# A change to a kernel

A Trainium2 kernel in Tile for eight cores. Each change is traced through the code before it is run; then its result is given, and at the end why.

## The inputs

From the reference program:

~~~python
D_MODEL = 1024
BATCH = 1
SEQ = 256
DEPTH = 1
DEC_BATCH = 1
DEC_SEQ = 256
PAST_LEN = 128
N_MOD = 6
D_SGU = D_MODEL
CHUNK = 128
SGU_HEADS = D_SGU // 128
SGU_HEAD_DIM = D_SGU // SGU_HEADS
D_POOL = D_MODEL
POOL_WINDOWS = (2, 4, 8, 16)
POOL_GROUPS = len(POOL_WINDOWS)
POOL_GROUP_DIM = D_POOL // POOL_GROUPS
N_BRANCH = 2
D_IN = 2 * D_SGU + D_POOL + N_BRANCH * D_MODEL
N_GROUPS = 4
EXPERTS_PER_GROUP = 8
N_EXPERTS = N_GROUPS * EXPERTS_PER_GROUP
TOP_K = 2
D_EXPERT = D_MODEL // 2
EXPERT_BLOCK = 128
ALPHA = (2.0 * DEPTH) ** 0.25
BETA = (8.0 * DEPTH) ** -0.25
LN_EPS = 1e-5
kernel_name = "hybrid_sgu_pool_hmoe_encoder"
_drawn_inputs = setup_float32
def setup_float32(seed: int = 0) -> dict:
    key = jax.random.key(0)
    ks = jax.random.split(key, 32)
    def nrm(k, shape, scale):
        return jax.random.normal(k, shape, jnp.float32) * scale
    L, D = DEPTH, D_MODEL
    return {
        "x_prompt": nrm(ks[0], (BATCH, SEQ, D), 1.0),
        "x_sample": nrm(ks[1], (DEC_BATCH, DEC_SEQ, D), 1.0),
        "c_prompt": nrm(ks[2], (BATCH, D), 1.0),
        "c_sample": nrm(ks[3], (DEC_BATCH, D), 1.0),
        "w_mod": nrm(ks[4], (L, D, N_MOD * D), 0.5 * D ** -0.5),
        "b_mod": nrm(ks[5], (L, N_MOD * D), 0.01),
        "w_in": nrm(ks[6], (L, D, D_IN), D ** -0.5),
        "b_in": nrm(ks[7], (L, D_IN), 0.01),
        "w_spatial": nrm(ks[8], (L, SGU_HEADS, CHUNK, CHUNK), CHUNK ** -0.5),
        "b_spatial": 1.0 + nrm(ks[9], (L, SGU_HEADS, CHUNK), 0.1),
        "sgu_g": 1.0 + nrm(ks[10], (L, D_SGU), 0.05),
        "sgu_b": nrm(ks[11], (L, D_SGU), 0.01),
        "w_pool": nrm(ks[12], (L, POOL_GROUPS, POOL_GROUP_DIM, POOL_GROUP_DIM), POOL_GROUP_DIM ** -0.5),
        "pool_scale": 1.0 + nrm(ks[13], (L, D_POOL), 0.05),
        "w_branch_a": nrm(ks[14], (L, D_SGU, D), D_SGU ** -0.5),
        "w_branch_b": nrm(ks[15], (L, D_POOL, D), D_POOL ** -0.5),
        "w_out": nrm(ks[16], (L, D, D), BETA * D ** -0.5),
        "ln1_g": 1.0 + nrm(ks[17], (L, D), 0.05),
        "ln1_b": nrm(ks[18], (L, D), 0.01),
        "w_router_group": nrm(ks[19], (L, D, N_GROUPS), D ** -0.5),
        "b_router_group": nrm(ks[20], (L, N_GROUPS), 0.01),
        "w_router_expert": nrm(ks[21], (L, D, N_EXPERTS), D ** -0.5),
        "b_router_expert": nrm(ks[22], (L, N_EXPERTS), 0.01),
        "w_exp_gate": nrm(ks[23], (L, N_EXPERTS, D, D_EXPERT), D ** -0.5),
        "w_exp_up": nrm(ks[24], (L, N_EXPERTS, D, D_EXPERT), D ** -0.5),
        "w_exp_down": nrm(ks[25], (L, N_EXPERTS, D_EXPERT, D), BETA * D_EXPERT ** -0.5),
        "ln2_g": 1.0 + nrm(ks[26], (L, D), 0.05),
        "ln2_b": nrm(ks[27], (L, D), 0.01),
    }
def setup_float32(seed=0):
    import zlib
    import numpy as np
    out = dict(_drawn_inputs(seed))
    spreads = {}
    factors = {'b_mod': 8.0,
     'b_in': 8.0,
     'b_spatial': 8.0,
     'sgu_g': 22.994,
     'sgu_b': 64.0,
     'pool_scale': 8.0,
     'ln1_b': 5.219,
     'b_router_group': 57.491,
     'b_router_expert': 51.264,
     'ln2_b': 6.241}
    for name, (base, spread) in spreads.items():
        noise = np.random.default_rng([zlib.crc32(name.encode()), seed]).standard_normal(out[name].shape)
        drawn = base * np.exp(spread * noise) if base else spread * noise
        out[name] = __import__('jax').numpy.asarray(drawn.astype(out[name].dtype))
    for name, factor in factors.items():
        out[name] = (out[name] * factor).astype(out[name].dtype)
    return out
def setup_inputs():
    return {k: jnp.asarray(v).astype(jnp.bfloat16) for k, v in setup_float32(0).items()}
~~~

## The kernel

This version passes the check below. Parts that the changes do not touch are left out, as marked.

~~~python
import numpy as np
import ml_dtypes
import concourse.bass as bass
from concourse import mybir
BF = mybir.dt.bfloat16
F32 = mybir.dt.float32
U32 = mybir.dt.uint32
I32 = mybir.dt.int32
ALU = mybir.AluOpType
ACT = mybir.ActivationFunctionType
AX = mybir.AxisListType
GROUPS = [list(range(8))]
ALL = ("core_a", "core_b", "hbm")
ALPHA = 2.0 ** 0.25
EPS = 1e-5
CAP = 128
SLOTS = 4 * CAP
NMIN = 32
def input_shard_spec():
    return {
        "x_prompt": (None, ALL, None),
        "x_sample": (None, ALL, None),
        "c_prompt": (None, ALL),
        "c_sample": (None, ALL),
        "w_mod": (None, ALL, None),
        "w_spatial": (None, ALL, None, None),
        "b_spatial": (None, ALL, None),
        "sgu_g": (None, ALL),
        "sgu_b": (None, ALL),
        "w_branch_a": (None, None, ALL),
        "w_branch_b": (None, None, ALL),
    }
def _consts():
    p = np.arange(128)
    ident = np.eye(128, dtype=np.float32)
# ... lines 36 to 38 left out
    c1 = np.concatenate([ident, pair, tri, onesh], axis=1).astype(ml_dtypes.bfloat16)
    mt = np.zeros((4, 256, 256), np.float32)
    for gi, w in enumerate((2, 4, 8, 16)):
# ... lines 42 to 48 left out
def kernel(tc, ins, outs):
    nc = tc.nc
    PE, DVE, AC, POOL, SP = nc.tensor, nc.vector, nc.scalar, nc.gpsimd, nc.sync
# ... lines 52 to 57 left out
    with es:
        es.enter_context(tc.manual_schedule(engines={
            mybir.EngineType.PE, mybir.EngineType.DVE, mybir.EngineType.Activation, mybir.EngineType.Pool, mybir.EngineType.SP}))
        sb = es.enter_context(tc.tile_pool(name="sb", bufs=1))
        psp = es.enter_context(tc.tile_pool(name="ps", bufs=1, space=bass.MemoryType.PSUM))
        SHARE = dict(
            xs2="R2x", hT="R3", mT="P2",
            xrec="A", frec="A", dall="C", xg="C", fs="C", aall="D", oh="D", y="D",
            wmod="WM", h2all="WM", win="W2", orec="W2", wout="WO", wlast="WO",
            wpl="P1", h2T="P1", wpT="P2", stm="P2", tA="R", r1="R", r2="R", tB="R2", h2f="R2",
            wbb="R3", iota_s="R3", wba="R4", x1="R4", wpb="R5", wrow="R5", xn="S1", h2b="S1",
            dT="S3", mg="S3", zp="S4", aT="S4", xs="S2", o="S2",
        )
        def T(shape, dt=F32, name=None):
            return sb.tile(list(shape), dt, name=name, tag=SHARE.get(name, name))
        def PS(name, dt=F32, shape=None, tag="ps", bufs=8):
            return psp.tile(shape or ([128, 512] if dt == F32 else [128, 1024]), dt, name=name, tag=tag, bufs=bufs)
        F16 = mybir.dt.float16
        cT = T([128, 2], BF, "cT")
        xt = T([128, 512], BF, "xt")
        c1 = T([128, 512], BF, "c1")
        wmod = T([128, 6144], BF, "wmod")
        ones1 = T([1, 128], BF, "ones1")
# ... lines 81 to 84 left out
        SP.dma_start(out=cT[:, 0:1], in_=ins["c_prompt"].rearrange("o p -> p o"))
        SP.dma_start(out=cT[:, 1:2], in_=ins["c_sample"].rearrange("o p -> p o"))
# ... lines 87 to 89 left out
        AC.dma_start(out=c1[:], in_=c1_d[:, :])
# ... lines 91 to 94 left out
        winv = ins["w_in"][0].rearrange("(k p) (m c) -> m p k c", p=128, m=5)
        def load_win(m, n=4):
            w = 8 // n
            return [SP.dma_start(out=win[:, m, w * i : w * i + w], in_=winv[m][:, w * i : w * i + w, bass.ds(pid * 128, 128)]) for i in range(n)]
        rows = T([64, 128], BF, "rows")
        SP.dma_start(out=rows[0:48, :], in_=ins["b_mod"][0].rearrange("(a b) -> a b", b=128))
        SP.dma_start(out=rows[48:53, :], in_=ins["b_in"][0].rearrange("(m c) -> m c", m=5)[:, bass.ds(pid * 128, 128)])
        SP.dma_start(out=rows[53:61, :], in_=ins["pool_scale"][0].rearrange("(a b) -> a b", b=128))
        rv = T([1, 384], BF, "rv")
        SP.dma_start(out=rv[:, 256:384], in_=ins["b_spatial"][0])
        SP.dma_start(out=rv[:, 0:128], in_=ins["b_in"][0:1, bass.ds(1024 + pid * 128, 128)])
        SP.dma_start(out=rv[:, 128:256], in_=ins["b_in"][0:1, bass.ds(2048 + pid * 128, 128)])
# ... lines 107 to 112 left out
        wout = T([128, 8, 1024], BF, "wout")
        lnp = T([128, 4, 512], BF, "lnp")
        wrg = T([128, 2, 16], BF, "wrg")
        wre = T([128, 2, 128], BF, "wre")
        rbr = T([1, 36], BF, "rbr")
        wg, wu, wd = [], [], []
        for e in range(4):
            wg.append(T([128, 2, 4, 512], BF, f"wg{e}")[:])
            if e < 3:
                wu.append(T([128, 2, 4, 512], BF, f"wu{e}")[:])
                wd.append(T([128, 4, 1024], BF, f"wd{e}")[:])
        def later_loads_1():
            r = load_win(0) + load_win(3) + load_win(4)
            SP.dma_start(out=mt[:], in_=mt_d[bass.ds(pid // 2, 1)].rearrange("g p a t -> p (g a) t"))
            SP.dma_start(out=wsp[:], in_=ins["w_spatial"][0, 0])
            SP.dma_start(out=sgb[:, 0], in_=ins["sgu_g"][0:1, :].broadcast_to([128, 128]))
            SP.dma_start(out=sgb[:, 1], in_=ins["sgu_b"][0:1, :].broadcast_to([128, 128]))
            for i in range(8):
                SP.dma_start(out=wmod[:, 2048 + 512 * i : 2560 + 512 * i], in_=ins["w_mod"][0, :, 2048 + 512 * i : 2560 + 512 * i])
            for g in range(4):
                SP.dma_start(out=wpl[:, g], in_=ins["w_pool"][0, g].rearrange("(a p) c -> p a c", p=128))
            for w_, nm in ((wbb, "w_branch_b"), (wba, "w_branch_a")):
                for i in range(4):
                    SP.dma_start(out=w_[:, 2 * i : 2 * i + 2], in_=ins[nm][0].rearrange("(k p) c -> p k c", p=128)[:, 2 * i : 2 * i + 2])
            SP.dma_start(out=wrg[:], in_=ins["w_router_group"][0].rearrange("(h p j) c -> p h (j c)", p=128, j=4))
            SP.dma_start(out=wre[:], in_=ins["w_router_expert"][0].rearrange("(h p j) c -> p h (j c)", p=128, j=4))
            SP.dma_start(out=rbr[:, 0:4], in_=ins["b_router_group"][0:1, :])
            SP.dma_start(out=rbr[:, 4:36], in_=ins["b_router_expert"][0:1, :])
            for k in range(8):
                for c in range(2):
                    SP.dma_start(out=wout[:, k, c * 512 : c * 512 + 512], in_=ins["w_out"][0, k * 128 : (k + 1) * 128, c * 512 : c * 512 + 512])
            for i, nm in enumerate(("ln1_g", "ln1_b", "ln2_g", "ln2_b")):
                for h in range(2):
                    SP.dma_start(out=lnp[h * 64 : (h + 1) * 64, i], in_=ins[nm][0:1, h * 512 : (h + 1) * 512].broadcast_to([64, 512]))
            for e in range(4):
                load_gu(wg[e], "w_exp_gate", e)
                if e < 3:
                    load_gu(wu[e], "w_exp_up", e)
                    load_dn(wd[e], e)
            return r
        def load_gu(t_, nm, e):
            v = ins[nm][0][bass.ds(pid + 8 * e, 1)].rearrange("e (h p j) f -> p (e h) (j f)", p=128, j=4)
            tv = t_.rearrange("p h j f -> p h (j f)")
            for h in range(2):
                for a in range(0, 2048, 512):
                    SP.dma_start(out=tv[:, h, a : a + 512], in_=v[:, h, a : a + 512])
        def load_dn(t_, e):
            v = ins["w_exp_down"][0][bass.ds(pid + 8 * e, 1)].rearrange("e (p c) f -> p (e c f)", c=4)
            tv = t_.rearrange("p c f -> p (c f)")
            for a in range(0, 4096, 512):
                SP.dma_start(out=tv[:, a : a + 512], in_=v[:, a : a + 512])
        xrec = T([128, 2, 8, 8, 32], BF, "xrec")
        mod1_rec = T([128, 8, 32], F32, "mod1_rec")
# ... lines 166 to 172 left out
        cc = es1.enter_context(
            tc.collective(replica_groups=GROUPS, shared_outs=[t[:] for t in recs], sems=len(recs) + 1, stream="c1"))
        X_X, X_M1, X_M2, X_V, X_D, X_A, X_MG, X_X2 = range(8)
        def allgather(cc, i, dst, src):
            inc = cc.remote_dma_broadcast_einops(dst, src, remote_sem=cc.sems[i], repeat="R p f -> S p R f")
            cc.wait_inc(cc.sems[i], inc, acquire=[dst])
        def alltoall(cc, i, dst, src):
            inc = cc.remote_dma_broadcast_einops(dst, src, remote_sem=cc.sems[i], rearrange="R p S f -> S p R f")
            cc.wait_inc(cc.sems[i], inc, acquire=[dst])
        ident = c1[:, 0:128]
        tri = c1[:, 256:384]
# ... lines 184 to 192 left out
        sg = [T([128, 4, CAP], BF, f"sg{i}") for i in range(2)]
# ... lines 194 to 197 left out
        mhalf = T([128, 4], F32, "mhalf")
# ... lines 199 to 205 left out
        iota8t = T([128, 8], F32, "iota8t")
        POOL.iota(iota8t[:], pattern=[[1, 8]], base=0, channel_multiplier=0, allow_small_or_imprecise_dtypes=True)
        iota8 = iota8t[:]
        iota_e = T([128, 4], F32, "iota_e")
        POOL.iota(iota_e[:], pattern=[[CAP, 4]], base=1, channel_multiplier=0, allow_small_or_imprecise_dtypes=True)
        iota_s = T([128, SLOTS], F16, "iota_sx")
        POOL.iota(iota_s[:], pattern=[[1, SLOTS]], base=0, channel_multiplier=0, allow_small_or_imprecise_dtypes=True)
        def warm(n):
            pz = PS("pz")
            for i in range(n):
                PE.matmul(pz[:], ident, c1[:], start=True, stop=True)
        nm_ = T([128, 1], F32, "nm_")
        def nmean2():
            return nm_[:]
        def pair_stats(src, nm, between=None):
            pm = PS(nm + "_pm")
            PE.matmul(pm[:, 0:2], ones1f[:], epsr[:], start=True, stop=False)
            st = T([128, 6], F32, nm + "_st")
            DVE.bn_stats(out=st[:], in_=src)
            mv = T([128, 2], F32, nm + "_mv")
            DVE.bn_aggr(out=mv[:], in_=st[:])
            PE.matmul(pm[:, 0:2], pairf[:], mv[:], start=False, stop=True)
            if between is not None:
                between()
            mean = T([128, 2], F32, nm + "_mean")
            DVE.tensor_copy(out=mean[:], in_=pm[:, 0:2])
            dm = T([128, 1], F32, nm + "_dm")
            DVE.tensor_tensor(out=dm[:], in0=mv[:, 0:1], in1=mean[:, 0:1], op=ALU.subtract)
            var = T([128, 1], F32, nm + "_var")
            DVE.scalar_tensor_tensor(out=var[:], in0=dm[:], scalar=dm[:], in1=mean[:, 1:2], op0=ALU.mult, op1=ALU.add)
            rstd = T([128, 1], F32, nm + "_rstd")
            POOL.tensor_tensor(out=rstd[:], in0=var[:], in1=mhalf[:, 0:1], op=ALU.pow)
            if between is not None:
                DVE.tensor_scalar(out=nm_[:], in0=mean[:, 0:1], scalar1=-1.0, scalar2=None, op0=ALU.mult)
            return mean[:, 0:1], rstd[:]
        th = T([128, 2], F32, "th")
        AC.activation(th[:], cT[:], ACT.Tanh, scale=0.5)
        sc_f = T([128, 2], F32, "sc_f")
        silc = T([128, 2], BF, "silc")
        DVE.scalar_tensor_tensor(out=sc_f[:], in0=th[:], scalar=1.0, in1=cT[:], op0=ALU.add, op1=ALU.mult)
        DVE.tensor_scalar(out=silc[:], in0=sc_f[:], scalar1=0.5, scalar2=None, op0=ALU.mult)
        AC.copy(pairf[:], c1[:, 128:256])
        pm1 = PS("mod1_ps")
        for m in range(16):
            PE.matmul(pm1[:, 2 * m : 2 * m + 2], wmod[:, m * 128 : (m + 1) * 128], silc[:], start=True, stop=True)
        mean0, rstd0 = pair_stats(xt[:], "l0")
        part1 = T([128, 32], F32, "part1")
        AC.copy(part1[:], pm1[:, 0:32])
        allgather(cc, X_M1, mod1_rec[:], part1[:])
        xn = T([128, 512], BF, "xn")
        DVE.tensor_scalar(out=xn[:], in0=xt[:], scalar1=mean0, scalar2=rstd0, op0=ALU.subtract, op1=ALU.mult)
# ... lines 257 to 262 left out
        DVE.tensor_copy(out=xnT[:].rearrange("p s c t -> p c s t"), in_=pxt[:, 0:512].rearrange("p (c s t) -> p c s t", c=8, s=2))
        col = T([128, 61], F32, "col")
        p1 = AC.copy(col[:], pcol[:, 0:61])
        for d in load_win(1, 2) + load_win(2, 2):
            tc.add_manual_dep(d.ins, p1.ins.name, mybir.DependencyInfo(mybir.DependencyClass.Sync, mybir.DependencyReason.DATA), reason="order")
# ... lines 268 to 270 left out
        DVE.tensor_reduce(out=mod1f[:].rearrange("p a b -> p (a b)"), in_=mod1_rec[:].rearrange("p r c -> p c r"), axis=AX.X, op=ALU.add)
# ... lines 272 to 283 left out
        DVE.tensor_copy(out=identf[:], in_=ident)
        DVE.tensor_copy(out=ident16[:], in_=c1[0:64, 0:64])
        for d in later_loads_1():
            tc.add_manual_dep(d.ins, last.ins.name, mybir.DependencyInfo(mybir.DependencyClass.Sync, mybir.DependencyReason.DATA), reason="order")
# ... lines 288 to 306 left out
        gt = T([128, 2, 512], BF, "gt")
        def proj(m):
            ps = PS("pug")
            for s in range(2):
                for k in range(8):
                    PE.matmul(ps[:, s * 256 : (s + 1) * 256], win[:, m, k], xrec[:, s, :, 2 * (k % 4) + k // 4, :], start=(k == 0), stop=(k == 7))
            if m == 0:
                AC.activation(uT[:], ps[:], ACT.Gelu_apprx_tanh, bias=col[:, 48:49])
            else:
                AC.activation(gt[:, m - 3], ps[:], ACT.Tanh, bias=bcol[:, m - 3 : m - 2], scale=0.5)
# ... lines 317 to 322 left out
        DVE.tensor_copy(out=dT[:], in_=pd[:])
# ... lines 324 to 327 left out
        DVE.tensor_copy(out=wsT[:], in_=pws[:, 0:128])
# ... lines 329 to 337 left out
        DVE.tensor_reduce(out=mu[:], in_=vr[:, :, :, 0].rearrange("p r t -> p t r"), axis=AX.X, op=ALU.add)
        DVE.tensor_scalar(out=mu[:], in0=mu[:], scalar1=0.125, scalar2=None, op0=ALU.mult)
        dmu = T([128, 8, 4], F32, "dmu")
        DVE.tensor_tensor(out=dmu[:], in0=vr[:, :, :, 0], in1=mu[:].unsqueeze(1).broadcast_to([128, 8, 4]), op=ALU.subtract)
        DVE.tensor_tensor(out=dmu[:], in0=dmu[:], in1=dmu[:], op=ALU.mult)
        DVE.tensor_tensor(out=dmu[:], in0=dmu[:], in1=vr[:, :, :, 1], op=ALU.add)
        rs = T([128, 4], F32, "rs")
        DVE.tensor_reduce(out=rs[:], in_=dmu[:].rearrange("p r t -> p t r"), axis=AX.X, op=ALU.add)
        DVE.tensor_scalar(out=rs[:], in0=rs[:], scalar1=0.125, scalar2=EPS, op0=ALU.mult, op1=ALU.add)
        POOL.tensor_tensor(out=rs[:], in0=rs[:], in1=mhalf[:], op=ALU.pow)
# ... lines 348 to 351 left out
        DVE.tensor_tensor(out=vln[:], in0=vln[:], in1=sgb[:, 0].unsqueeze(1).broadcast_to([128, 4, 128]), op=ALU.mult)
        DVE.tensor_tensor(out=vln[:], in0=vln[:], in1=sgb[:, 1].unsqueeze(1).broadcast_to([128, 4, 128]), op=ALU.add)
# ... lines 354 to 358 left out
        DVE.tensor_tensor(out=aT[:], in0=pmx[:], in1=uT[:], op=ALU.mult)
# ... lines 360 to 382 left out
        DVE.scalar_tensor_tensor(out=tB[:], in0=gt[:, 1], scalar=1.0, in1=pB[:], op0=ALU.add, op1=ALU.mult)
        mod2f = T([128, 32, 2], F32, "mod2f")
        DVE.tensor_reduce(out=mod2f[:].rearrange("p a b -> p (a b)"), in_=mod2_rec[:].rearrange("p r c -> p c r"), axis=AX.X, op=ALU.add)
        DVE.tensor_tensor(out=mod2f[:], in0=mod2f[:], in1=col[:, 16:48].unsqueeze(2).broadcast_to([128, 32, 2]), op=ALU.add)
        mod2 = T([128, 32, 2], BF, "mod2")
        DVE.tensor_scalar(out=mod2[:, 0:8], in0=mod2f[:, 0:8], scalar1=0.5, scalar2=None, op0=ALU.mult)
        DVE.tensor_copy(out=mod2[:, 8:32], in_=mod2f[:, 8:32])
        DVE.tensor_scalar(out=mod2[:, 16:24], in0=mod2f[:, 16:24], scalar1=1.0, scalar2=None, op0=ALU.add)
        modb = T([128, 4, 512], BF, "modb")
        def bc_mod(i):
            pb = PS("pmb")
            for j in range(4):
                for c in range(4):
                    h, q = c // 2, c % 2
                    PE.matmul(pb[c * 32 : c * 32 + 32, j * 128 : (j + 1) * 128], mod2[:, i * 8 + h * 4 + j, q : q + 1].broadcast_to([128, 32]), ident,
                              start=True, stop=True, tile_position=(0, 32 * c))
            AC.copy(modb[:, i], pb[:])
# ... lines 400 to 403 left out
        DVE.scalar_tensor_tensor(out=tA[:], in0=gt[:, 0], scalar=1.0, in1=pA[:], op0=ALU.add, op1=ALU.mult)
        mg = T([128, 8, 2, 32], BF, "mg")
        DVE.tensor_tensor(out=mg[:].rearrange("p r s t -> p s r t"), in0=tA[:].rearrange("p (s r t) -> p s r t", s=2, r=8),
                          in1=tB[:].rearrange("p (s r t) -> p s r t", s=2, r=8), op=ALU.add)
        alltoall(cc, X_MG, mrec[:], mg[:].rearrange("p r s t -> p r (s t)"))
        es1.close()
        for i in range(4):
            bc_mod(i)
        pt = PS("pt")
        for k in range(8):
            for h in range(2):
                PE.matmul(pt[h * 64 : (h + 1) * 64, :], mrec[:, k], wout[:, k, h * 512 : (h + 1) * 512], start=(k == 0), stop=(k == 7),
                          tile_position=(0, 64 * h))
        wlast = T([128, 2, 4096], BF, "wlast")
        wu.append(wlast[:, 0].rearrange("p (h j f) -> p h j f", h=2, j=4))
        wd.append(wlast[:, 1].rearrange("p (c f) -> p c f", c=4))
        load_gu(wu[3], "w_exp_up", 3)
        load_dn(wd[3], 3)
        h2all = T([128, 8, 512], BF, "h2all")
        grec = T([128, 8, 32], F32, "grec")
        frec = T([128, 8, 512], BF, "frec")
        orec = T([128, 8, 512], BF, "orec")
        es2 = contextlib.ExitStack()
        cc = es2.enter_context(
            tc.collective(replica_groups=GROUPS, shared_outs=[t[:] for t in (h2all, grec, frec, orec)], sems=4, stream="c2"))
        wr = T([128, 8, 36], BF, "wr")
        AC.copy(wr[:, :, 0:4], wrg[:].rearrange("p h (j c) -> p (h j) c", j=4))
        AC.copy(wr[:, :, 4:36], wre[:].rearrange("p h (j c) -> p (h j) c", j=4))
        pmt = [PS("pmt", BF), PS("pmt", BF)]
        mT = T([128, 2, 4, 128], BF, "mT")
        pbc = PS("pbc")
        BC = T([128, 2, 36], F32, "BC")
        for i in range(2):
            mv_ = modb[:, 2 - i].rearrange("p (m j) -> p j m", j=4)
            for j in range(4):
                PE.transpose(pmt[i][:, j * 128 : (j + 1) * 128], mv_[:, j], ident)
            AC.copy(mT[:, i].rearrange("p j t -> p (j t)"), pmt[i][:, 0:512])
        def router_consts():
            for i in range(2):
                for d in range(2):
                    PE.matmul(pbc[d * 64 : (d + 1) * 64, i * 36 : (i + 1) * 36], (ones1 if i else zeros1)[:, 0:64], rbr[:], start=True, stop=False, tile_position=(0, 64 * d))
                for k in range(8):
                    for d in range(2):
                        PE.matmul(pbc[d * 64 : (d + 1) * 64, i * 36 : (i + 1) * 36], mT[:, i, k % 4, (k // 4) * 64 : (k // 4) * 64 + 64], wr[:, k], start=False, stop=(k == 7),
                                  tile_position=(0, 64 * d))
            AC.copy(BC[:].rearrange("p i c -> p (i c)"), pbc[:, 0:72])
            AC.activation(actw[:], ones1[:], ACT.Exp)
        r1 = T([128, 512], F32, "r1")
        DVE.tensor_tensor(out=r1[:], in0=pt[:], in1=modb[:, 0], op=ALU.mult)
        DVE.scalar_tensor_tensor(out=r1[:], in0=xt[:], scalar=ALPHA, in1=r1[:], op0=ALU.mult, op1=ALU.add)
        mean1, rstd1 = pair_stats(r1[:], "l1")
        router_consts()
        x1 = T([128, 512], F32, "x1")
        DVE.scalar_tensor_tensor(out=x1[:], in0=r1[:], scalar=mean1, in1=lnp[:, 0], op0=ALU.subtract, op1=ALU.mult)
        DVE.scalar_tensor_tensor(out=x1[:], in0=x1[:], scalar=rstd1, in1=lnp[:, 1], op0=ALU.mult, op1=ALU.add)
        xs2 = T([128, 512], F32, "xs2")
        mean2, rstd2 = pair_stats(x1[:], "l2", lambda: DVE.tensor_tensor(out=xs2[:], in0=x1[:], in1=modb[:, 2], op=ALU.mult))
        pht = PS("pht")
        xv = xs2[:].rearrange("p (m j) -> p j m", j=4)
        hT = T([128, 2, 4, 128], BF, "hT")
        for j in range(4):
            PE.transpose(pht[:, j * 128 : (j + 1) * 128], xv[:, j], identf[:])
        for q in range(2):
            AC.copy(hT[:, 0, 2 * q : 2 * q + 2].rearrange("p j t -> p (j t)"), pht[:, q * 256 : (q + 1) * 256])
            DVE.tensor_tensor(out=hT[:, 1, 2 * q : 2 * q + 2].rearrange("p j t -> p (j t)"), in0=pht[:, q * 256 : (q + 1) * 256],
                              in1=hT[:, 0, 2 * q : 2 * q + 2].rearrange("p j t -> p (j t)"), op=ALU.subtract)
        pl = PS("pl")
        n = 0
        for j in range(4):
            for i in range(2):
                for h in range(2):
                    for d in range(2):
                        PE.matmul(pl[d * 64 : (d + 1) * 64, 0:36], hT[:, i, j, h * 64 : (h + 1) * 64], wr[:, h * 4 + j], start=(n == 0), stop=(n == 15),
                                  tile_position=(0, 64 * d))
                    n += 1
        h2f = T([128, 512], F32, "h2f")
        DVE.scalar_tensor_tensor(out=h2f[:], in0=modb[:, 2], scalar=nmean2(), in1=xs2[:], op0=ALU.mult, op1=ALU.add)
        h2b = T([128, 512], BF, "h2b")
        DVE.scalar_tensor_tensor(out=h2b[:], in0=h2f[:], scalar=rstd2, in1=modb[:, 1], op0=ALU.mult, op1=ALU.add)
        allgather(cc, 0, h2all[:], h2b[:])
        L = T([128, 36], F32, "L")
        DVE.scalar_tensor_tensor(out=L[:], in0=BC[:, 0], scalar=nmean2(), in1=pl[:, 0:36], op0=ALU.mult, op1=ALU.add)
        DVE.scalar_tensor_tensor(out=L[:], in0=L[:], scalar=rstd2, in1=BC[:, 1], op0=ALU.mult, op1=ALU.add)
        DVE.tensor_copy(out=lgp[:, 0:4], in_=L[:, 0:4])
        gm8 = T([128, 8], F32, "gm8")
        DVE.max(out=gm8[:], in_=lgp[:])
        gix = T([128, 8], U32, "gix")
        DVE.max_index(out=gix[:], in_max=gm8[:], in_values=lgp[:])
        gixf = T([128, 1], F32, "gixf")
        DVE.tensor_copy(out=gixf[:], in_=gix[:, 0:1])
        gmask = T([128, 4], F32, "gmask")
        DVE.tensor_scalar(out=gmask[:], in0=iota8[:, 0:4], scalar1=gixf[:], scalar2=None, op0=ALU.is_equal)
        ngm = T([128, 1], F32, "ngm")
        DVE.tensor_scalar(out=ngm[:], in0=gm8[:, 0:1], scalar1=-1.0, scalar2=None, op0=ALU.mult)
# ... lines 498 to 501 left out
        DVE.tensor_tensor(out=les[:], in0=L[:, 4:36].rearrange("p (g e) -> p g e", g=4), in1=gmask[:].unsqueeze(2).broadcast_to([128, 4, 8]), op=ALU.mult)
        lsel = T([128, 8], F32, "lsel")
        DVE.tensor_reduce(out=lsel[:], in_=les[:].rearrange("p g e -> p e g"), axis=AX.X, op=ALU.add)
        t8 = T([128, 8], F32, "t8")
        DVE.max(out=t8[:], in_=lsel[:])
        tix = T([128, 8], U32, "tix")
        DVE.max_index(out=tix[:], in_max=t8[:], in_values=lsel[:])
        tixf = T([128, 2], F32, "tixf")
        DVE.tensor_copy(out=tixf[:], in_=tix[:, 0:2])
        dlt = T([128, 1], F32, "dlt")
        DVE.tensor_tensor(out=dlt[:], in0=t8[:, 1:2], in1=t8[:, 0:1], op=ALU.subtract)
        e1 = T([128, 1], F32, "e1")
        AC.activation(e1[:], dlt[:], ACT.Exp)
        AC.activation(actw[:], ones1[:], ACT.Silu)
        den = T([128, 1], F32, "den")
        DVE.scalar_tensor_tensor(out=den[:], in0=e1[:], scalar=1.0, in1=gsum[:], op0=ALU.add, op1=ALU.mult)
        w01 = T([128, 2], F32, "w01")
        DVE.reciprocal(out=w01[:, 0:1], in_=den[:])
        DVE.tensor_tensor(out=w01[:, 1:2], in0=w01[:, 0:1], in1=e1[:], op=ALU.mult)
        g8a = T([128, 8], F32, "g8a")
        DVE.tensor_scalar(out=g8a[:], in0=iota8, scalar1=tixf[:, 0:1], scalar2=w01[:, 0:1], op0=ALU.is_equal, op1=ALU.mult)
        g8b = T([128, 8], F32, "g8b")
        DVE.tensor_scalar(out=g8b[:], in0=iota8, scalar1=tixf[:, 1:2], scalar2=w01[:, 1:2], op0=ALU.is_equal, op1=ALU.mult)
        DVE.tensor_tensor(out=g8a[:], in0=g8a[:], in1=g8b[:], op=ALU.add)
        G = T([128, 4, 8], F32, "G")
        DVE.tensor_tensor(out=G[:], in0=gmask[:].unsqueeze(2).broadcast_to([128, 4, 8]), in1=g8a[:].unsqueeze(1).broadcast_to([128, 4, 8]), op=ALU.mult)
        allgather(cc, 1, grec[:], G[:].rearrange("p g e -> p (g e)"))
        mine = T([128, 8, 4], F32, "mine")
        DVE.tensor_copy(out=mine[:], in_=grec[:].rearrange("p r (g e) -> p r g e", g=4)[:, :, :, bass.ds(pid, 1)].rearrange("p r g e -> p r (g e)"))
        msk = T([128, 8, 4], F32, "msk")
        DVE.tensor_scalar(out=msk[:], in0=mine[:], scalar1=0.0, scalar2=None, op0=ALU.is_gt)
        mskb = T([128, 8, 4], BF, "mskb")
        DVE.tensor_copy(out=mskb[:], in_=msk[:])
        warm(14)
        pp = PS("pp")
        PE.matmul(pp[:, 0:36], onesh, z32[:], start=True, stop=False)
        for r in range(8):
            PE.matmul(pp[:, 4 * (r + 1) : 36], onesh, mskb[:, r].unsqueeze(1).broadcast_to([128, 8 - r, 4]), start=False, stop=False)
        PE.matmul(pp[:, 0:32], tri, mskb[:].rearrange("p r e -> p (r e)"), start=False, stop=True)
        cnt = T([128, 5], F32, "cnt")
        cnti = T([1, 8], I32, "cnti")
        DVE.tensor_scalar(out=cnti[:, 0:4], in0=pp[0:1, 32:36], scalar1=float(NMIN), scalar2=float(CAP), op0=ALU.max, op1=ALU.min)
        mk = T([128, 8, 4], F32, "mk")
        DVE.scalar_tensor_tensor(out=mk[:], in0=pp[:, 0:32].rearrange("p (r e) -> p r e", e=4), scalar=float(CAP), in1=msk[:], op0=ALU.is_lt, op1=ALU.mult)
        sl = T([128, 8, 4], F32, "sl")
        DVE.tensor_tensor(out=sl[:], in0=pp[:, 0:32].rearrange("p (r e) -> p r e", e=4), in1=iota_e[:].unsqueeze(1).broadcast_to([128, 8, 4]), op=ALU.add)
        DVE.tensor_tensor(out=sl[:], in0=sl[:], in1=mk[:], op=ALU.mult)
        slot = T([128, 8], F32, "slot")
        DVE.tensor_reduce(out=slot[:], in_=sl[:], axis=AX.X, op=ALU.add)
        DVE.tensor_scalar(out=slot[:], in0=slot[:], scalar1=-1.0, scalar2=None, op0=ALU.add)
        ppS = T([128, 32], F32, "ppS")
        AC.copy(ppS[:], pp[:, 0:32])
        oh = T([128, 8, SLOTS], BF, "oh")
        for r in range(8):
            DVE.tensor_scalar(out=oh[:, r], in0=iota_s[:], scalar1=slot[:, r : r + 1], scalar2=None, op0=ALU.is_equal)
        wtok = T([128, 8], F32, "wtok")
        DVE.tensor_reduce(out=wtok[:], in_=mine[:], axis=AX.X, op=ALU.add)
        warm(4)
        srs = {}
        for eng in (PE, AC):
            srs[eng] = []
            for e in range(4):
                nv = eng.value_load(cnti[0:1, e : e + 1], min_val=NMIN, max_val=CAP)
                sr = eng.shape_register(e)
                eng.move_shape([sr], [[(1, nv)] if eng is PE else [(1, nv), (CAP, 4)]])
                srs[eng].append(sr)
        h2v = h2all[:].rearrange("p r (m j) -> p r j m", j=4)
        xg = T([128, 8, SLOTS], BF, "xg")
        for j in range(4):
            pg = [PS("pg0"), PS("pg1")]
            for r in range(8):
                for h in range(2):
                    PE.matmul(pg[h][:], h2v[h * 64 : (h + 1) * 64, r, j], oh[h * 64 : (h + 1) * 64, r], start=(r == 0), stop=(r == 7))
            DVE.tensor_copy(out=xg[:, j], in_=pg[0][:])
            AC.copy(xg[:, 4 + j], pg[1][:])
        slot16 = T([128, 8], F16, "slot16")
        DVE.tensor_copy(out=slot16[:], in_=slot[:])
        whl = T([128, 2, 8], BF, "whl")
        DVE.tensor_copy(out=whl[:, 0], in_=wtok[:])
        DVE.tensor_tensor(out=whl[:, 1], in0=wtok[:], in1=whl[:, 0], op=ALU.subtract)
        stm = T([128, 4, 512], BF, "stm")
        def scatter_mat():
            psl = PS("psl")
            pwt = PS("pwt")
            for r in range(8):
                PE.matmul(psl[:, r * 64 : (r + 1) * 64], slot16[0:64, r : r + 1].broadcast_to([64, 128]), ident16[:], start=True, stop=True)
            for r in range(8):
                for i in range(2):
                    PE.matmul(pwt[:, r * 64 : (r + 1) * 64], whl[0:64, i, r : r + 1].broadcast_to([64, 128]), c1[0:64, 0:64], start=(i == 0), stop=(i == 1))
            wrow = T([128, 512], F32, "wrow")
            AC.copy(wrow[:], pwt[:])
            for e in range(4):
                DVE.scalar_tensor_tensor(out=stm[:, e], in0=psl[:], scalar=iota_p[:, e : e + 1], in1=wrow[:], op0=ALU.is_equal, op1=ALU.mult)
        y = T([128, 4, 1024], BF, "y")
        hids = {}
        hid = [T([128, 4, CAP], BF, f"hid{i}") for i in range(2)]
        def gate_up(e):
            sr, sa = srs[PE][e], srs[AC][e]
            pgt, put = PS("pgt"), PS("put")
# ... lines 601 to 610 left out
            hids[e] = hid[e % 2]
        def down(e):
            for n in range(2):
                py = PS("py")
                for f in range(4):
                    PE.matmul(py[0:CAP, :], hids[e][:, f], wd[e][:, f, n * 512 : (n + 1) * 512], start=(f == 0), stop=(f == 3))
                if n == 0:
                    DVE.tensor_copy(out=y[:, e, 0:512], in_=py[0:CAP, :])
                else:
                    AC.copy(y[:, e, 512:1024], py[0:CAP, :])
# ... lines 621 to 628 left out
        fs = T([128, 8, 512], BF, "fs")
        pfs = {}
        def scatter(s, es_):
            if s not in pfs:
                pfs[s] = PS("pf")
            for e in es_:
                for h in range(2):
                    PE.matmul(pfs[s][h * 64 : (h + 1) * 64, :], stm[:, e, s * 64 : (s + 1) * 64], y[:, e, h * 512 : (h + 1) * 512], start=(e == 0), stop=(e == 3),
                              tile_position=(0, 64 * h))
            if es_[-1] == 3:
                if s % 2 == 0:
                    DVE.tensor_copy(out=fs[:, s], in_=pfs[s][:])
                else:
                    AC.copy(fs[:, s], pfs[s][:])
        for s in range(6):
            scatter(s, [0, 1, 2])
        down(3)
        for s in range(6):
            scatter(s, [3])
        for s in range(6, 8):
            scatter(s, [0, 1, 2, 3])
        alltoall(cc, 2, frec[:], fs[:])
        pF = PS("pF")
        for r in range(8):
            PE.matmul(pF[:], ident, frec[:, r], start=(r == 0), stop=(r == 7))
        r2 = T([128, 512], F32, "r2")
        DVE.tensor_tensor(out=r2[:], in0=pF[:], in1=modb[:, 3], op=ALU.mult)
        DVE.scalar_tensor_tensor(out=r2[:], in0=x1[:], scalar=ALPHA, in1=r2[:], op0=ALU.mult, op1=ALU.add)
        mean3, rstd3 = pair_stats(r2[:], "l3")
        DVE.scalar_tensor_tensor(out=r2[:], in0=r2[:], scalar=mean3, in1=lnp[:, 2], op0=ALU.subtract, op1=ALU.mult)
        o = T([128, 512], BF, "o")
        DVE.scalar_tensor_tensor(out=o[:], in0=r2[:], scalar=rstd3, in1=lnp[:, 3], op0=ALU.mult, op1=ALU.add)
        allgather(cc, 3, orec[:], o[:])
        es2.close()
        for s in range(2):
            for h in range(2):
                eng = SP if h == 0 else AC
                eng.dma_start(out=outs[s][0].rearrange("(r t) d -> t r d", t=32)[:, :, h * 512 : (h + 1) * 512],
                              in_=orec[h * 64 + s * 32 : h * 64 + s * 32 + 32])
~~~

## The check

Each version is built for the chip and then run in the instruction-level simulator with its race detector on. The run must end, and the outputs must be finite and agree with the reference within bounds. A version can fail by a data race, a semaphore race, a deadlock, NaN or inf, wrong values, a read of memory that it has not written, or a refusal by the build. The simulator fills memory that was never written with NaN and refuses most reads of bytes that still belong to an earlier tile. Tile gives a tile its slot at its first write; tiles of one tag take their slots in the order in which the code first writes them, while other ready work may be reordered; a deadlock over slots is found when the kernel is built.

## Change 1, to the kernel above

~~~diff
--- before.py
+++ after.py
@@ -16,6 +16,7 @@
 CAP = 128
 SLOTS = 4 * CAP
 NMIN = 32
+LIM = CAP
 def input_shard_spec():
     return {
         "x_prompt": (None, ALL, None),
@@ -61,6 +62,7 @@
         sb = es.enter_context(tc.tile_pool(name="sb", bufs=1))
         psp = es.enter_context(tc.tile_pool(name="ps", bufs=1, space=bass.MemoryType.PSUM))
         SHARE = dict(
+            o2="P1", ow="R", x2="R2", y2="R2x", st2="R3",
             xs2="R2x", hT="R3", mT="P2",
             xrec="A", frec="A", dall="C", xg="C", fs="C", aall="D", oh="D", y="D",
             wmod="WM", h2all="WM", win="W2", orec="W2", wout="WO", wlast="WO",
@@ -121,6 +123,7 @@
             if e < 3:
                 wu.append(T([128, 2, 4, 512], BF, f"wu{e}")[:])
                 wd.append(T([128, 4, 1024], BF, f"wd{e}")[:])
+        held = {}
         def later_loads_1():
             r = load_win(0) + load_win(3) + load_win(4)
             SP.dma_start(out=mt[:], in_=mt_d[bass.ds(pid // 2, 1)].rearrange("g p a t -> p (g a) t"))
@@ -145,7 +148,7 @@
                 for h in range(2):
                     SP.dma_start(out=lnp[h * 64 : (h + 1) * 64, i], in_=ins[nm][0:1, h * 512 : (h + 1) * 512].broadcast_to([64, 512]))
             for e in range(4):
-                load_gu(wg[e], "w_exp_gate", e)
+                held[e] = load_gu(wg[e], "w_exp_gate", e)
                 if e < 3:
                     load_gu(wu[e], "w_exp_up", e)
                     load_dn(wd[e], e)
@@ -153,9 +156,7 @@
         def load_gu(t_, nm, e):
             v = ins[nm][0][bass.ds(pid + 8 * e, 1)].rearrange("e (h p j) f -> p (e h) (j f)", p=128, j=4)
             tv = t_.rearrange("p h j f -> p h (j f)")
-            for h in range(2):
-                for a in range(0, 2048, 512):
-                    SP.dma_start(out=tv[:, h, a : a + 512], in_=v[:, h, a : a + 512])
+            return [SP.dma_start(out=tv[:, h, a : a + 512], in_=v[:, h, a : a + 512]) for h in range(2) for a in range(0, 2048, 512)]
         def load_dn(t_, e):
             v = ins["w_exp_down"][0][bass.ds(pid + 8 * e, 1)].rearrange("e (p c) f -> p (e c f)", c=4)
             tv = t_.rearrange("p c f -> p (c f)")
@@ -217,11 +218,12 @@
         nm_ = T([128, 1], F32, "nm_")
         def nmean2():
             return nm_[:]
-        def pair_stats(src, nm, between=None):
+        def pair_stats(src, nm, between=None, st=None):
             pm = PS(nm + "_pm")
             PE.matmul(pm[:, 0:2], ones1f[:], epsr[:], start=True, stop=False)
-            st = T([128, 6], F32, nm + "_st")
-            DVE.bn_stats(out=st[:], in_=src)
+            if st is None:
+                st = T([128, 6], F32, nm + "_st")
+                DVE.bn_stats(out=st[:], in_=src)
             mv = T([128, 2], F32, nm + "_mv")
             DVE.bn_aggr(out=mv[:], in_=st[:])
             PE.matmul(pm[:, 0:2], pairf[:], mv[:], start=False, stop=True)
@@ -234,9 +236,9 @@
             var = T([128, 1], F32, nm + "_var")
             DVE.scalar_tensor_tensor(out=var[:], in0=dm[:], scalar=dm[:], in1=mean[:, 1:2], op0=ALU.mult, op1=ALU.add)
             rstd = T([128, 1], F32, nm + "_rstd")
-            POOL.tensor_tensor(out=rstd[:], in0=var[:], in1=mhalf[:, 0:1], op=ALU.pow)
             if between is not None:
                 DVE.tensor_scalar(out=nm_[:], in0=mean[:, 0:1], scalar1=-1.0, scalar2=None, op0=ALU.mult)
+            POOL.tensor_tensor(out=rstd[:], in0=var[:], in1=mhalf[:, 0:1], op=ALU.pow)
             return mean[:, 0:1], rstd[:]
         th = T([128, 2], F32, "th")
         AC.activation(th[:], cT[:], ACT.Tanh, scale=0.5)
@@ -421,11 +423,11 @@
         load_dn(wd[3], 3)
         h2all = T([128, 8, 512], BF, "h2all")
         grec = T([128, 8, 32], F32, "grec")
-        frec = T([128, 8, 512], BF, "frec")
-        orec = T([128, 8, 512], BF, "orec")
+        frec = T([128, 2, 8, 256], BF, "frec")
+        orec = T([128, 2, 8, 256], BF, "orec")
         es2 = contextlib.ExitStack()
         cc = es2.enter_context(
-            tc.collective(replica_groups=GROUPS, shared_outs=[t[:] for t in (h2all, grec, frec, orec)], sems=4, stream="c2"))
+            tc.collective(replica_groups=GROUPS, shared_outs=[t[:] for t in (h2all, grec, frec, orec)], sems=6, stream="c2"))
         wr = T([128, 8, 36], BF, "wr")
         AC.copy(wr[:, :, 0:4], wrg[:].rearrange("p h (j c) -> p (h j) c", j=4))
         AC.copy(wr[:, :, 4:36], wre[:].rearrange("p h (j c) -> p (h j) c", j=4))
@@ -458,6 +460,10 @@
         DVE.scalar_tensor_tensor(out=x1[:], in0=x1[:], scalar=rstd1, in1=lnp[:, 1], op0=ALU.mult, op1=ALU.add)
         xs2 = T([128, 512], F32, "xs2")
         mean2, rstd2 = pair_stats(x1[:], "l2", lambda: DVE.tensor_tensor(out=xs2[:], in0=x1[:], in1=modb[:, 2], op=ALU.mult))
+        h2f = T([128, 512], F32, "h2f")
+        POOL.scalar_tensor_tensor(out=h2f[:], in0=modb[:, 2], scalar=nmean2(), in1=xs2[:], op0=ALU.mult, op1=ALU.add)
+        h2b = T([128, 512], BF, "h2b")
+        POOL.scalar_tensor_tensor(out=h2b[:], in0=h2f[:], scalar=rstd2, in1=modb[:, 1], op0=ALU.mult, op1=ALU.add)
         pht = PS("pht")
         xv = xs2[:].rearrange("p (m j) -> p j m", j=4)
         hT = T([128, 2, 4, 128], BF, "hT")
@@ -476,10 +482,6 @@
                         PE.matmul(pl[d * 64 : (d + 1) * 64, 0:36], hT[:, i, j, h * 64 : (h + 1) * 64], wr[:, h * 4 + j], start=(n == 0), stop=(n == 15),
                                   tile_position=(0, 64 * d))
                     n += 1
-        h2f = T([128, 512], F32, "h2f")
-        DVE.scalar_tensor_tensor(out=h2f[:], in0=modb[:, 2], scalar=nmean2(), in1=xs2[:], op0=ALU.mult, op1=ALU.add)
-        h2b = T([128, 512], BF, "h2b")
-        DVE.scalar_tensor_tensor(out=h2b[:], in0=h2f[:], scalar=rstd2, in1=modb[:, 1], op0=ALU.mult, op1=ALU.add)
         allgather(cc, 0, h2all[:], h2b[:])
         L = T([128, 36], F32, "L")
         DVE.scalar_tensor_tensor(out=L[:], in0=BC[:, 0], scalar=nmean2(), in1=pl[:, 0:36], op0=ALU.mult, op1=ALU.add)
@@ -524,10 +526,14 @@
         DVE.tensor_scalar(out=g8b[:], in0=iota8, scalar1=tixf[:, 1:2], scalar2=w01[:, 1:2], op0=ALU.is_equal, op1=ALU.mult)
         DVE.tensor_tensor(out=g8a[:], in0=g8a[:], in1=g8b[:], op=ALU.add)
         G = T([128, 4, 8], F32, "G")
-        DVE.tensor_tensor(out=G[:], in0=gmask[:].unsqueeze(2).broadcast_to([128, 4, 8]), in1=g8a[:].unsqueeze(1).broadcast_to([128, 4, 8]), op=ALU.mult)
+        gi = DVE.tensor_tensor(out=G[:], in0=gmask[:].unsqueeze(2).broadcast_to([128, 4, 8]), in1=g8a[:].unsqueeze(1).broadcast_to([128, 4, 8]), op=ALU.mult)
+        for d in held[1][:1]:
+            tc.add_manual_dep(d.ins, gi.ins.name, mybir.DependencyInfo(mybir.DependencyClass.Sync, mybir.DependencyReason.DATA), reason="order")
         allgather(cc, 1, grec[:], G[:].rearrange("p g e -> p (g e)"))
         mine = T([128, 8, 4], F32, "mine")
         DVE.tensor_copy(out=mine[:], in_=grec[:].rearrange("p r (g e) -> p r g e", g=4)[:, :, :, bass.ds(pid, 1)].rearrange("p r g e -> p r (g e)"))
+        wtok = T([128, 8], F32, "wtok")
+        DVE.tensor_reduce(out=wtok[:], in_=mine[:], axis=AX.X, op=ALU.add)
         msk = T([128, 8, 4], F32, "msk")
         DVE.tensor_scalar(out=msk[:], in0=mine[:], scalar1=0.0, scalar2=None, op0=ALU.is_gt)
         mskb = T([128, 8, 4], BF, "mskb")
@@ -540,45 +546,49 @@
         PE.matmul(pp[:, 0:32], tri, mskb[:].rearrange("p r e -> p (r e)"), start=False, stop=True)
         cnt = T([128, 5], F32, "cnt")
         cnti = T([1, 8], I32, "cnti")
-        DVE.tensor_scalar(out=cnti[:, 0:4], in0=pp[0:1, 32:36], scalar1=float(NMIN), scalar2=float(CAP), op0=ALU.max, op1=ALU.min)
+        DVE.tensor_scalar(out=cnti[:, 0:4], in0=pp[0:1, 32:36], scalar1=float(NMIN), scalar2=float(max(LIM, NMIN)), op0=ALU.max, op1=ALU.min)
+        DVE.tensor_reduce(out=cnt[0:1, 4:5], in_=pp[0:1, 32:36], axis=AX.X, op=ALU.max)
         mk = T([128, 8, 4], F32, "mk")
-        DVE.scalar_tensor_tensor(out=mk[:], in0=pp[:, 0:32].rearrange("p (r e) -> p r e", e=4), scalar=float(CAP), in1=msk[:], op0=ALU.is_lt, op1=ALU.mult)
+        DVE.scalar_tensor_tensor(out=mk[:], in0=pp[:, 0:32].rearrange("p (r e) -> p r e", e=4), scalar=float(LIM), in1=msk[:], op0=ALU.is_lt, op1=ALU.mult)
         sl = T([128, 8, 4], F32, "sl")
         DVE.tensor_tensor(out=sl[:], in0=pp[:, 0:32].rearrange("p (r e) -> p r e", e=4), in1=iota_e[:].unsqueeze(1).broadcast_to([128, 8, 4]), op=ALU.add)
         DVE.tensor_tensor(out=sl[:], in0=sl[:], in1=mk[:], op=ALU.mult)
         slot = T([128, 8], F32, "slot")
         DVE.tensor_reduce(out=slot[:], in_=sl[:], axis=AX.X, op=ALU.add)
         DVE.tensor_scalar(out=slot[:], in0=slot[:], scalar1=-1.0, scalar2=None, op0=ALU.add)
+        AC.copy(cnti[:, 4:5], cnt[0:1, 4:5])
         ppS = T([128, 32], F32, "ppS")
         AC.copy(ppS[:], pp[:, 0:32])
+        slot16 = T([128, 8], F16, "slot16")
+        AC.copy(slot16[:], slot[:])
+        whl = T([128, 2, 8], BF, "whl")
+        AC.copy(whl[:, 0], wtok[:])
+        whl1 = lambda: DVE.tensor_tensor(out=whl[:, 1], in0=wtok[:], in1=whl[:, 0], op=ALU.subtract)
         oh = T([128, 8, SLOTS], BF, "oh")
         for r in range(8):
             DVE.tensor_scalar(out=oh[:, r], in0=iota_s[:], scalar1=slot[:, r : r + 1], scalar2=None, op0=ALU.is_equal)
-        wtok = T([128, 8], F32, "wtok")
-        DVE.tensor_reduce(out=wtok[:], in_=mine[:], axis=AX.X, op=ALU.add)
-        warm(4)
-        srs = {}
-        for eng in (PE, AC):
-            srs[eng] = []
-            for e in range(4):
-                nv = eng.value_load(cnti[0:1, e : e + 1], min_val=NMIN, max_val=CAP)
-                sr = eng.shape_register(e)
-                eng.move_shape([sr], [[(1, nv)] if eng is PE else [(1, nv), (CAP, 4)]])
-                srs[eng].append(sr)
+        whl1()
+        warm(9)
         h2v = h2all[:].rearrange("p r (m j) -> p r j m", j=4)
         xg = T([128, 8, SLOTS], BF, "xg")
+        srs = {}
+        def load_counts():
+            for eng in (PE, AC):
+                srs[eng] = []
+                for e in range(4):
+                    nv = eng.value_load(cnti[0:1, e : e + 1], min_val=NMIN, max_val=CAP)
+                    sr = eng.shape_register(e)
+                    eng.move_shape([sr], [[(1, nv)] if eng is PE else [(1, nv), (CAP, 4)]])
+                    srs[eng].append(sr)
         for j in range(4):
+            if j == 1:
+                load_counts()
             pg = [PS("pg0"), PS("pg1")]
             for r in range(8):
                 for h in range(2):
                     PE.matmul(pg[h][:], h2v[h * 64 : (h + 1) * 64, r, j], oh[h * 64 : (h + 1) * 64, r], start=(r == 0), stop=(r == 7))
             DVE.tensor_copy(out=xg[:, j], in_=pg[0][:])
             AC.copy(xg[:, 4 + j], pg[1][:])
-        slot16 = T([128, 8], F16, "slot16")
-        DVE.tensor_copy(out=slot16[:], in_=slot[:])
-        whl = T([128, 2, 8], BF, "whl")
-        DVE.tensor_copy(out=whl[:, 0], in_=wtok[:])
-        DVE.tensor_tensor(out=whl[:, 1], in0=wtok[:], in1=whl[:, 0], op=ALU.subtract)
         stm = T([128, 4, 512], BF, "stm")
         def scatter_mat():
             psl = PS("psl")
@@ -647,21 +657,79 @@
             scatter(s, [3])
         for s in range(6, 8):
             scatter(s, [0, 1, 2, 3])
-        alltoall(cc, 2, frec[:], fs[:])
-        pF = PS("pF")
-        for r in range(8):
-            PE.matmul(pF[:], ident, frec[:, r], start=(r == 0), stop=(r == 7))
+        novf = nc.values_load(cnti[0:1, 4:5], min_val=0, max_val=512)
+        with tc.If(novf > LIM):
+            boff = T([128, 1], F32, "boff")
+            DVE.memset(boff[:], float(LIM))
+            with tc.For_i(0, -(-(512 - LIM) // CAP)):
+                for e in range(4):
+                    tg = T([128, 8], F32, "tg")
+                    DVE.tensor_scalar(out=tg[:], in0=ppS[:].rearrange("p (r e) -> p r e", e=4)[:, :, e], scalar1=boff[:], scalar2=1.0, op0=ALU.subtract, op1=ALU.add)
+                    DVE.tensor_tensor(out=tg[:], in0=tg[:], in1=msk[:, :, e], op=ALU.mult)
+                    DVE.tensor_scalar(out=tg[:], in0=tg[:], scalar1=-1.0, scalar2=None, op0=ALU.add)
+                    o2 = T([128, 8, CAP], BF, "o2")
+                    ow = T([128, 8, CAP], BF, "ow")
+                    for r in range(8):
+                        DVE.tensor_scalar(out=o2[:, r], in0=iota_s[:, 0:CAP], scalar1=tg[:, r : r + 1], scalar2=None, op0=ALU.is_equal)
+                        DVE.tensor_scalar(out=ow[:, r], in0=o2[:, r], scalar1=wtok[:, r : r + 1], scalar2=None, op0=ALU.mult)
+                    x2 = T([128, 8, CAP], BF, "x2")
+                    pq = [PS("pq0"), PS("pq1")]
+                    for j in range(4):
+                        for r in range(8):
+                            for h in range(2):
+                                PE.matmul(pq[h][:, j * CAP : (j + 1) * CAP], h2v[h * 64 : (h + 1) * 64, r, j], o2[h * 64 : (h + 1) * 64, r], start=(r == 0), stop=(r == 7))
+                    DVE.tensor_copy(out=x2[:, 0:4].rearrange("p j c -> p (j c)"), in_=pq[0][:])
+                    AC.copy(x2[:, 4:8].rearrange("p j c -> p (j c)"), pq[1][:])
+                    pq = [PS("pq0"), PS("pq1")]
+                    for (p_, w_) in ((pq[0], wg[e]), (pq[1], wu[e])):
+                        wv = w_.rearrange("p h j (m c) -> p h j c m", c=4)
+                        for f in range(4):
+                            for k in range(8):
+                                PE.matmul(p_[:, f * CAP : (f + 1) * CAP], wv[:, k // 4, k % 4, f], x2[:, k], start=(k == 0), stop=(k == 7))
+                    AC.activation(sg[0][:].rearrange("p f c -> p (f c)"), pq[0][:], ACT.Silu)
+                    DVE.tensor_tensor(out=hid[0][:].rearrange("p f c -> p (f c)"), in0=sg[0][:].rearrange("p f c -> p (f c)"), in1=pq[1][:], op=ALU.mult)
+                    y2 = T([128, 1024], BF, "y2")
+                    for n in range(2):
+                        py = PS("pq0")
+                        for f in range(4):
+                            PE.matmul(py[:], hid[0][:, f], wd[e][:, f, n * 512 : (n + 1) * 512], start=(f == 0), stop=(f == 3))
+                        AC.copy(y2[:, n * 512 : (n + 1) * 512], py[:])
+                    pT = PS("pT", BF)
+                    for r in range(8):
+                        PE.transpose(pT[:, r * 64 : (r + 1) * 64], ow[0:64, r], c1[0:64, 0:64])
+                    st2 = T([128, 512], BF, "st2")
+                    AC.copy(st2[:], pT[:, 0:512])
+                    for s in range(8):
+                        pf = PS("pf")
+                        for h in range(2):
+                            PE.matmul(pf[h * 64 : (h + 1) * 64, :], st2[:, s * 64 : (s + 1) * 64], y2[:, h * 512 : (h + 1) * 512], start=True, stop=True, tile_position=(0, 64 * h))
+                        DVE.tensor_tensor(out=fs[:, s], in0=pf[:], in1=fs[:, s], op=ALU.add)
+                DVE.tensor_scalar(out=boff[:], in0=boff[:], scalar1=float(CAP), scalar2=None, op0=ALU.add)
+        H2 = 256
+        for q in range(2):
+            alltoall(cc, 2 + q, frec[:, q].rearrange("p r f -> p r f"), fs[:, :, q * H2 : (q + 1) * H2])
+        warm(12)
         r2 = T([128, 512], F32, "r2")
-        DVE.tensor_tensor(out=r2[:], in0=pF[:], in1=modb[:, 3], op=ALU.mult)
-        DVE.scalar_tensor_tensor(out=r2[:], in0=x1[:], scalar=ALPHA, in1=r2[:], op0=ALU.mult, op1=ALU.add)
-        mean3, rstd3 = pair_stats(r2[:], "l3")
-        DVE.scalar_tensor_tensor(out=r2[:], in0=r2[:], scalar=mean3, in1=lnp[:, 2], op0=ALU.subtract, op1=ALU.mult)
-        o = T([128, 512], BF, "o")
-        DVE.scalar_tensor_tensor(out=o[:], in0=r2[:], scalar=rstd3, in1=lnp[:, 3], op0=ALU.mult, op1=ALU.add)
-        allgather(cc, 3, orec[:], o[:])
+        st3 = T([128, 2, 6], F32, "st3")
+        for q in range(2):
+            cs = slice(q * H2, (q + 1) * H2)
+            pF = PS("pF")
+            for r in range(8):
+                PE.matmul(pF[:, 0:H2], ident, frec[:, q, r], start=(r == 0), stop=(r == 7))
+            DVE.tensor_tensor(out=r2[:, cs], in0=pF[:, 0:H2], in1=modb[:, 3, cs], op=ALU.mult)
+            DVE.scalar_tensor_tensor(out=r2[:, cs], in0=x1[:, cs], scalar=ALPHA, in1=r2[:, cs], op0=ALU.mult, op1=ALU.add)
+            DVE.bn_stats(out=st3[:, q], in_=r2[:, cs])
+        mean3, rstd3 = pair_stats(None, "l3", st=st3)
+        o = T([128, 2, H2], BF, "o")
+        for q in range(2):
+            cs = slice(q * H2, (q + 1) * H2)
+            DVE.scalar_tensor_tensor(out=r2[:, cs], in0=r2[:, cs], scalar=mean3, in1=lnp[:, 2, cs], op0=ALU.subtract, op1=ALU.mult)
+            DVE.scalar_tensor_tensor(out=o[:, q], in0=r2[:, cs], scalar=rstd3, in1=lnp[:, 3, cs], op0=ALU.mult, op1=ALU.add)
+            allgather(cc, 4 + q, orec[:, q], o[:, q])
         es2.close()
-        for s in range(2):
-            for h in range(2):
-                eng = SP if h == 0 else AC
-                eng.dma_start(out=outs[s][0].rearrange("(r t) d -> t r d", t=32)[:, :, h * 512 : (h + 1) * 512],
-                              in_=orec[h * 64 + s * 32 : h * 64 + s * 32 + 32])
+        for q in range(2):
+            for s in range(2):
+                for h in range(2):
+                    eng = SP if h == 0 else AC
+                    eng.dma_start(out=outs[s][0].rearrange("(r t) d -> t r d", t=32)[:, :, h * 512 + q * H2 : h * 512 + (q + 1) * H2],
+                                  in_=orec[h * 64 + s * 32 : h * 64 + s * 32 + 32, q])
~~~

### Trace

1. The hunks in order.
   - `LIM = CAP` = 128. SHARE gains o2→P1, ow→R, x2→R2, y2→R2x, st2→R3.
   - `held[e]` keeps the list that `load_gu` now returns.
   - `pair_stats` takes `st`; the `nm_` write moves ahead of the POOL pow.
   - frec and orec become [128,2,8,256]; c2 sems go from 4 to 6.
   - h2f and h2b move to POOL and earlier in the text.
   - A manual dependency links `held[1][0]` and `gi`.
   - wtok, slot16 and whl move up; `cnt[0:1,4:5]` and `cnti[:,4:5]` are written; `load_counts` runs at j == 1; warm(4) becomes warm(9).
   - An If/For_i overflow block is added.
   - The tail splits into two halves of 256 columns.

2. `load_gu`: the comprehension walks h = 0,1 and a = 0,512,1024,1536, the same eight DMAs in the same order. `held = {}` is bound before `later_loads_1` runs, and that call precedes `held[1][:1]`. The names are all bound.

3. Which way does the manual dependency point? The passing use `add_manual_dep(d.ins, p1.ins.name)` has d as a load written after p1, so d waits for p1. Here the first wg[1] load waits for G, which is written much later. Can G need anything behind that load on SP? SP's printed order is loads for cT, rows, rv, win, mt, wsp, sgb, wmod, wpl, wbb, wba, wrg, wre, rbr, wout, lnp, wg0, wu0, wd0, then wg1 onward, then wlast. G needs modb, wout, lnp, wr, rbr, x1 and pl, whose loads all precede wg1. Behind it lie expert weights 1 to 3, first read in `gate_up` and `down`, after G, and the output stores. wlast shares WO with wout; wout's last reader is the `pt` matmul, which precedes G, and nothing before G reads wlast. No cycle in printed lines. Which queue carries the collective's descriptors and handshake is not printed; a use of SP there, between wg1 and G, would be the one way to a hang.

4. POOL h2f: operands modb[:,2], `nm_`, xs2 are all SBUF; the Trainium skill bars GpSimd only from PSUM. `nm_` is written by DVE inside `pair_stats(..., "l2", lambda...)`, before h2f is written in the code. rstd2 comes from the POOL pow just ahead. Does POOL order alone carry h2f into h2b? The skill warns of stale reads only when another core's partitions are read; here each partition reads itself, and the tracked dependency adds a wait. h2b's tag S1 held xn and R2 held tB, both consumed earlier. xs2 is still read by the transposes, read against read. Sound.

5. Count path: pp[0:1,32:36] is PSUM, read by DVE into cnt[0:1,4:5], and AC copies that SBUF float to int32 cnti[:,4:5]. cnti elements 0..3 come from the DVE clamp, with max(128,32) = 128 as before; 5..7 are never read. Can the novf load precede the AC write? Both touch tracked tile cnti, and the load is written later. Maximum tokens 8·64 = 512, matching max_val=512.

6. whl: AC writes whl[:,0] from wtok, which DVE wrote right after mine. `whl1()` runs on DVE after the eight oh writes and waits on AC; AC's earlier copies need cnt, pp, slot and wtok, all DVE writes ahead of oh. No crossed wait. `load_counts` fills srs at j = 1, before `gate_up` reads it; the values and registers are unchanged.

7. Overflow block, tags. o2 is 8·128·2 = 2048 B in P1, where wpl takes 4·2·256·2 = 4096 B. ow 2048 B matches r1; x2 2048 B matches h2f; y2 2048 B matches xs2; st2 1024 B sits under hT's 2048 B. Earlier tenants r1, h2f, xs2 and hT had their last readers before the If. r2, in R, is written first after the If. New tags are only boff, tg and st3, under 100 B.

8. Overflow block, arithmetic. For_i bound is -(-(384)//128) = 3. Trip 0: boff = 128; position 128 gives tg = (128-128+1)·1-1 = 0, slot 0. Trip 1: boff = 256; trip 2: 384, whose slots reach 511. Unselected tokens give -1 and match no iota. The main path keeps positions below 128, so no token counts twice. `iota_s[:, 0:CAP]` lives under its own name iota_sx.

9. Overflow block, PSUM. For j, pq[0] takes row tile 0 and pq[1] row tile 64, so two row tiles never write one bank. Each 128-column group runs r = 0..7 before the next j; a later start clears bits, not finished data. Gate and up: wv[:,k//4,k%4,f] is [128,128] with m stride 4, pairing with wd's `(p c)` rows, c = f. y2 is [128,1024]. The transpose of ow[0:64,r] gives [128,64] in the bf16 bank, eight of them filling 512 columns. pf halves use column tiles 0 and 64, as in `scatter`. `tensor_tensor(fs, pf, fs)` has only one PSUM input, the allowed number. At most a few banks are live: pfs tiles are all evacuated by then. wg, wu, wd, h2all, msk and ppS still hold their data.

10. Tail. Sems: h2all 0, G 1, alltoall 2 and 3, allgather 4 and 5; six distinct ones, so no increment meets a foreign wait. q = 0 sends fs[:,:,0:256] to frec[:,0], q = 1 the rest; both shapes are [128,8,256]. Sums land in pF[:,0:256] and then r2[:,cs]. Both frec halves are acquired before the matmuls, and both r2 halves are written before the second pass rewrites them.

11. Statistics: is st3 complete when `bn_aggr` reads [128,2,6]? q = 0 and q = 1 each write six values over 256 columns, so equal counts aggregate to 512-column statistics. `src=None` is not touched because st is given. `between` is None, so `nm_` is untouched.

12. Output: o[:,q] is [128,256] and orec[:,q] [128,8,256]. The DMA reads [32,8,256] and writes columns h·512+q·256 up to +256; over h and q these are 0, 256, 512, 768, covering 1024 once for each s.

13. Weighing: no printed line gives a certain fault. The riskiest new access is the wg[1] load held behind G; it closes because every load that G needs stands before wg[1] in `later_loads_1`. Some doubt remains over the collective's own queue use and the builder's handling of If with For_i. The forecast is that the check is passed.

Verdict before the run: it passes the check (chance of passing: 77 in 100).

### Result

The version was refused by the build.

~~~text
ValueError: I-1038: Engine Pool is invalid for TensorScalarPtr instruction. Must be DVE. A scalar_tensor_tensor runs only on the Vector engine (DVE), and the compiler refuses the program. Use nc.vector.scalar_tensor_tensor
~~~

## Trying a fix

The message says that a `scalar_tensor_tensor`, built as a TensorScalarPtr instruction, was given to Pool and may run only on DVE. The change wrote two of them: `POOL.scalar_tensor_tensor(out=h2f[:], ...)` and `POOL.scalar_tensor_tensor(out=h2b[:], ...)`. Before it both ran on DVE. Step 4 checked only memory spaces and ordering, not whether Pool accepts the instruction. All other printed `scalar_tensor_tensor` calls are on DVE. A repair that keeps the work on Pool has to compute (modb[:, 2]·nm_ + xs2)·rstd2 + modb[:, 1] with an instruction that Pool takes. The passing version already runs `POOL.tensor_tensor` for the pow. Four of those, with the [128, 1] operands broadcast over 512 columns, keep the work on Pool and at its early place. Returning the lines to DVE would build too, but would give up that move.

~~~diff
--- before.py
+++ after.py
@@ -462,7 +462,9 @@
         mean2, rstd2 = pair_stats(x1[:], "l2", lambda: DVE.tensor_tensor(out=xs2[:], in0=x1[:], in1=modb[:, 2], op=ALU.mult))
         h2f = T([128, 512], F32, "h2f")
-        POOL.scalar_tensor_tensor(out=h2f[:], in0=modb[:, 2], scalar=nmean2(), in1=xs2[:], op0=ALU.mult, op1=ALU.add)
+        POOL.tensor_tensor(out=h2f[:], in0=modb[:, 2], in1=nmean2().broadcast_to([128, 512]), op=ALU.mult)
+        POOL.tensor_tensor(out=h2f[:], in0=h2f[:], in1=xs2[:], op=ALU.add)
         h2b = T([128, 512], BF, "h2b")
-        POOL.scalar_tensor_tensor(out=h2b[:], in0=h2f[:], scalar=rstd2, in1=modb[:, 1], op0=ALU.mult, op1=ALU.add)
+        POOL.tensor_tensor(out=h2f[:], in0=h2f[:], in1=rstd2.broadcast_to([128, 512]), op=ALU.mult)
+        POOL.tensor_tensor(out=h2b[:], in0=h2f[:], in1=modb[:, 1], op=ALU.add)
         pht = PS("pht")
         xv = xs2[:].rearrange("p (m j) -> p j m", j=4)
~~~

No `scalar_tensor_tensor` is left on Pool, and the four replacements do the same multiplications and additions in the same order, with h2f in float32 and one rounding into bfloat16 h2b. No tile, slot or semaphore is added, and every operand is in SBUF. The new risk is Pool refusing mixed bfloat16 and float32 inputs. The larger one is a fault that the early refusal hid, in the forward dependency of wg[1], the If block or the split tail. Chance of passing: 73 in 100.

The patched version passed the check.

The patched version passes the check; it was not run on a chip. The run confirms that Pool accepts `tensor_tensor` with broadcast operands and with bfloat16 and float32 inputs mixed. The patch cures the fault for the check and adds no order beyond the data's own. It gives up the fused form, four Pool instructions standing for two. The two replacements were run together, so the run does not test either alone. No other printed call has the slip.

## Why change 1 failed

The rule that decides comes from the message: the instruction built for a `scalar_tensor_tensor` is bound to one engine, wherever its operands lie. Before the change both calls were issued on that engine, and the printed POOL arithmetic was `tensor_tensor` with `ALU.pow`, so the rule was never broken. Which of the two new calls raised the refusal is not said; likely the h2f one, written first, but both break the rule.

On a chip. The build refuses this version, so no program exists and nothing reaches a chip.

The trace in hindsight. Step 4 went wrong. It passed the h2f and h2b calls because "the Trainium skill bars GpSimd only from PSUM". That settles operand memory, not whether Pool takes the instruction; absence of a bar on one page was read as permission. The printed code hinted at the rule without stating it, since the passing kernel kept every visible call of this kind on DVE. Step 13 is false for the same reason where it says that "no printed line gives a certain fault": both POOL lines are printed, and its forecast of a pass fell with them. The risk it named, the wg[1] load behind G, was not the point.

One smaller claim was wrong. Step 6 counts pp among the DVE writes, but PE matmuls write it; they too come ahead of oh, so its conclusion stands. The If block, the dependency and the tail stand unchanged in the patched version, which passes; whether that run entered the If block is not shown.

To carry over. When a change moves an instruction to another engine, check that this engine accepts that very instruction, besides its operands' memories; a `scalar_tensor_tensor` belongs on DVE, and Pool is refused.
